# Two-layer trunk: gated FFNs around a pooling, recurrence and attention mixer

A Trainium2 kernel in Tile, and a series of changes to it. Each change is traced through the code, then its result is given.

The kernel keeps a 256-token activation `self.x` in SBUF and runs, for each of two layers, an FFN, a mixer and a second FFN. Weights arrive as 1024-column halves on the SP queue into four `stage` slots, and ScalarE and VectorE split each half into `hi` and `lo` F32R tiles held in five slots per tag. `mm3` then forms each product with these weights from three matmuls into PSUM, where `pg` and `py` hold four one-bank tiles each. In the FFN, four `ys` tiles in `py` accumulate the down projection over all eleven blocks, and `fin` adds them, halved, to `self.x` during the last one. Data dependencies are tracked in traced order, and a tile gives up its slot after its last accessor.

## The inputs

The reference program's inputs, by name, type and shape:

~~~text
x: float32 [1, 256, 1024]
ffn1_norm: float32 [2, 1024]
ffn1_w_gate: float32 [2, 1024, 2816]
ffn1_w_up: float32 [2, 1024, 2816]
ffn1_w_down: float32 [2, 2816, 1024]
mix_norm: float32 [2, 1024]
w_in: float32 [2, 1024, 3072]
q_norm: float32 [2, 8, 64]
k_norm: float32 [2, 8, 64]
rel_bias: float32 [32, 8]
pool_w: float32 [2, 4, 64, 64]
pool_scale: float32 [2, 256]
hgrn_lb_logits: float32 [2, 2, 256]
hgrn_norm: float32 [2, 64]
w_out: float32 [2, 1024, 1024]
ffn2_norm: float32 [2, 1024]
ffn2_w_gate: float32 [2, 1024, 2816]
ffn2_w_up: float32 [2, 1024, 2816]
ffn2_w_down: float32 [2, 2816, 1024]
~~~

## The kernel

This version passes the check below.

~~~python
from contextlib import ExitStack
import numpy as np
import concourse.bass as bass
import concourse.tile as tile
from concourse import mybir
F32 = mybir.dt.float32
F32R = mybir.dt.float32r
U8 = mybir.dt.uint8
AF = mybir.ActivationFunctionType
ALU = mybir.AluOpType
PSUM = bass.MemoryType.PSUM
DRAM = bass.MemoryType.DRAM
P = 128
D = 1024
T = 256
KC = D // P
DFF = 2816
NB = DFF // 256
DEPTH = 2
EPS = 1e-6
NEG = -1e30
LEVELS = (1, 2, 4, 8, 16, 32, 64)
C_GAIN = 0
C_QG = 48
C_KG = 56
C_PS = 64
C_HN = 68
C_LB = 70
C_PW = 78
N_PRM = C_PW + 512
K_ID = 0
K_BO = 128
K_NSEL = 256
K_EPS = 257
K_ONE = 258
K_CNT = 260
N_CST = K_CNT + 512
HALF = 1024
IN_NAMES = ("hq", "zp", "q0", "q1", "k0", "k1", "hi", "v0", "v1", "hg")
TOKEN_MAJOR = ("hi", "v0", "v1")
LOOK = 4
FFN_HALVES = 6 * NB
IN_HALVES = 24
OUT_HALVES = 8
N_HALVES = DEPTH * (2 * FFN_HALVES + IN_HALVES + OUT_HALVES)
class Trunk:
    def __init__(self, ctx, tc, x_in, wall, prm_in, rel_in, cst_in, cst2_in, msk_in, y_out):
        self.tc, self.nc = tc, tc.nc
        self.wall, self.y_out = wall, y_out
        nc = self.nc
        pool = lambda name, bufs=1, **k: ctx.enter_context(tc.tile_pool(name=name, bufs=bufs, **k))
        self.cp = pool("const")
        self.stg = pool("stage", 4)
        self.whl = pool("whl", LOOK + 1)
        self.xp = pool("xp")
        self.wk = pool("wk", 2)
        self.mx = pool("mx")
        self.pg = pool("pg", 4, space=PSUM)
        self.py = pool("py", 4, space=PSUM)
        self.dr = pool("dr", space=DRAM)
        self.stage_t, self.split_t = {}, {}
        self.n_dma = 0
        self.n_split = 0
        self.cur = 0
        self.x = self.cp.tile([P, KC, T], F32, name="x")
        self.prm = self.cp.tile([P, N_PRM], F32, name="prm")
        self.cst = self.cp.tile([P, N_CST], F32, name="cst")
        self.msk = self.cp.tile([P, len(LEVELS), P], U8, name="msk")
        self.ones = self.cp.tile([P, P], F32, name="ones")
        self.bias = self.cp.tile([P, 2, 8, T], F32, name="bias")
        self.reset = self.cp.tile([P, 16, 64], F32, name="reset")
        self.lbc = self.cp.tile([P, 3, 4], F32, name="lbc")
        self.qgs = self.cp.tile([P, 8], F32, name="qgs")
        xr = x_in.rearrange("p (k t) -> p k t", k=KC)
        for j in range(4):
            nc.sync.dma_start(self.x[:, 2 * j:2 * j + 2, :], xr[:, 2 * j:2 * j + 2, :])
        nc.scalar.dma_start(self.prm, prm_in)
        nc.scalar.dma_start(self.cst, cst_in)
        self.feed_dma(0)
        self.ident = self.cst[:, K_ID:K_ID + P]
        self.bones = self.cst[:, K_BO:K_BO + P]
        self.eps = self.cst[:, K_EPS:K_EPS + 1]
        self.one = self.cst[:, K_ONE:K_ONE + 1]
        nc.vector.memset(self.ones, 1.0)
        self.rel_in, self.cst2_in, self.msk_in = rel_in, cst2_in, msk_in
    def feed_dma(self, upto):
        nc = self.nc
        while self.n_dma <= min(upto, N_HALVES - 1):
            t = self.stg.tile([P, HALF], F32, tag="stage", name="stage")
            nc.sync.dma_start(t, self.wall[self.n_dma])
            self.stage_t[self.n_dma] = t
            self.n_dma += 1
    def feed_split(self, upto):
        nc = self.nc
        while self.n_split <= min(upto, N_HALVES - 1):
            i = self.n_split
            self.feed_dma(i)
            st = self.stage_t.pop(i)
            hi = self.whl.tile([P, HALF], F32R, tag="hi", name="whi")
            lo = self.whl.tile([P, HALF], F32R, tag="lo", name="wlo")
            nc.scalar.activation(hi, st, AF.Copy)
            nc.vector.tensor_tensor(lo, st, hi.bitcast(F32), op=ALU.subtract)
            self.split_t[i] = (hi, lo)
            self.n_split += 1
    def ahead(self, i):
        self.feed_dma(i + LOOK + 4)
        self.feed_split(i + LOOK)
    def mm3(self, out, wh, wl, ah, al, start, stop):
        nc = self.nc
        nc.tensor.matmul(out, lhsT=wh, rhs=ah, start=start, stop=False, skip_group_check=True)
        nc.tensor.matmul(out, lhsT=wh, rhs=al, start=False, stop=False, skip_group_check=True)
        nc.tensor.matmul(out, lhsT=wl, rhs=ah, start=False, stop=stop, skip_group_check=True)
    def half(self, i, n):
        hi, lo = self.split_t[i]
        v = lambda t: t.rearrange("p (k c) -> p k c", k=n)
        return v(hi), v(lo)
    def proj_pair(self, i0, accs, mid=None):
        self.ahead(i0)
        ws = [self.half(i0 + n, KC) for n in range(4)]
        order = [(kc, n) for kc in range(4) for n in range(4)] + [(kc, n) for n in range(4) for kc in range(4, KC)]
        for kc, n in order:
            if (kc, n) == (KC - 1, 1) and mid is not None:
                mid()
            wh, wl = ws[n]
            self.mm3(accs[n // 2][:, n % 2, :], wh[:, kc, :], wl[:, kc, :], self.xh[:, kc, :], self.xl[:, kc, :],
                     start=(kc == 0 and n % 2 == 0), stop=(kc == KC - 1 and n % 2 == 1))
    def proj_half(self, i, acc, c):
        self.ahead(i)
        wh, wl = self.half(i, KC)
        for kc in range(KC):
            self.mm3(acc[:, c, :], wh[:, kc, :], wl[:, kc, :], self.xh[:, kc, :], self.xl[:, kc, :],
                     start=(kc == 0 and c == 0), stop=(kc == KC - 1 and c == 1))
    def tok_half(self, i, acc, c):
        self.ahead(i)
        wh, wl = self.half(i, 4)
        for tt in range(2):
            for kk in range(4):
                k = 4 * c + kk
                self.mm3(acc[:, tt, :], self.xh[:, k, tt * P:tt * P + P], self.xl[:, k, tt * P:tt * P + P],
                         wh[:, kk, :], wl[:, kk, :], start=(k == 0 and tt == 0), stop=(k == KC - 1 and tt == 1))
    def down(self, i, ys, ah, al, first, last, post=None):
        for c in range(KC):
            if c % 4 == 0:
                self.ahead(i + c // 4)
                wh, wl = self.half(i + c // 4, 2)
            s = slice(c % 4 * P, c % 4 * P + P)
            for f in range(2):
                self.mm3(ys[c // 2][:, c % 2, :], wh[:, f, s], wl[:, f, s], ah[:, f, :], al[:, f, :],
                         start=(first and c % 2 == 0 and f == 0), stop=(last and f == 1 and c % 2 == 1))
            if post is not None and c % 2 == 1:
                post(c // 2)
    def t2(self, name, dt=F32):
        return self.wk.tile([P, 2, T], dt, tag="t2", name=name, bufs=8)
    def new_xt(self):
        self.xh = self.xp.tile([P, KC, T], F32R, tag="xh", name="xh", bufs=2)
        self.xl = self.xp.tile([P, KC, T], F32R, tag="xl", name="xl", bufs=2)
        self.sf = self.wk.tile([P, T], F32, tag="sf", name="sf", bufs=1)
    def norm_pair(self, stage, j):
        nc = self.nc
        for k in (2 * j, 2 * j + 1):
            g = self.prm[:, C_GAIN + stage * 8 + k:C_GAIN + stage * 8 + k + 1]
            nc.scalar.activation(self.xh[:, k, :], self.x[:, k, :], AF.Copy, scale=g)
            nc.vector.scalar_tensor_tensor(self.xl[:, k, :], self.x[:, k, :], g, self.xh[:, k, :].bitcast(F32),
                                           op0=ALU.mult, op1=ALU.subtract)
        sq = self.t2("sq")
        nc.scalar.activation(sq, self.x[:, 2 * j:2 * j + 2, :], AF.Square)
        if j == 3 and stage % 3 != 2:
            self.tables = self.tc.keep_in_program_order(
                nc.scalar.preload_act_table_set("natural_log_exp_and_others"))
        if j == 0:
            nc.gpsimd.tensor_tensor(self.sf, sq[:, 0, :], sq[:, 1, :], op=ALU.add)
        else:
            nc.gpsimd.tensor_tensor(sq[:, 0, :], sq[:, 0, :], sq[:, 1, :], op=ALU.add)
            nc.gpsimd.tensor_tensor(self.sf, self.sf, sq[:, 0, :], op=ALU.add)
    def rms(self, cols=False):
        nc = self.nc
        n = 2 * T if cols else T
        ps = self.pg.tile([P, 512], F32, tag="g", name="ssq")
        nc.tensor.matmul(ps[:, 0:T], lhsT=self.ones, rhs=self.sf, start=True, stop=not cols, skip_group_check=True)
        if cols:
            for tt in range(2):
                nc.tensor.matmul(ps[:, T + tt * P:T + tt * P + P], lhsT=self.sf[:, tt * P:tt * P + P], rhs=self.ones,
                                 start=False, stop=(tt == 1), skip_group_check=True)
        r = self.wk.tile([P, 512], F32, tag="r", name="r", bufs=1)
        with self.tc.issue_after(self.tables.ins):
            nc.scalar.activation(r[:, 0:n], ps[:, 0:n], AF.Ln, scale=1.0 / D, bias=self.eps)
        nc.scalar.activation(r[:, 0:n], r[:, 0:n], AF.Exp, scale=-0.5)
        self.r = r
    def rb(self):
        return self.r[:, None, 0:T].to_broadcast([P, 2, T])
    def ffn(self, stage, post):
        nc = self.nc
        i0 = self.cur
        seq = []
        for b in range(NB):
            seq += [("g", b), ("u", b)]
            if b:
                seq.append(("d", b - 1))
        seq.append(("d", NB - 1))
        idx = {s: i0 + 2 * n for n, s in enumerate(seq)}
        hs = {}
        ys = None
        for b in range(NB):
            if b == 4 and stage == 0:
                self.setup()
            ga = self.pg.tile([P, 2, T], F32, tag="g", name="ga")
            ua = self.pg.tile([P, 2, T], F32, tag="g", name="ua")
            if b == 0:
                self.proj_pair(idx["g", 0], (ga, ua), mid=self.rms)
            else:
                for c in range(2):
                    self.proj_half(idx["g", b] + c, ga, c)
                for c in range(2):
                    self.proj_half(idx["u", b] + c, ua, c)
            g2 = self.t2("g2")
            u2 = self.t2("u2")
            hh = self.t2("hh", F32R)
            hl = self.t2("hl", F32R)
            nc.vector.tensor_tensor(g2, ga, self.rb(), op=ALU.mult)
            nc.scalar.activation(g2, g2, AF.Silu)
            nc.vector.tensor_tensor(u2, ua, self.rb(), op=ALU.mult)
            nc.vector.tensor_tensor(u2, u2, g2, op=ALU.mult)
            nc.scalar.activation(hh, u2, AF.Copy)
            nc.vector.tensor_tensor(hl, u2, hh.bitcast(F32), op=ALU.subtract)
            hs[b] = (hh, hl)
            if b == 0:
                ys = [self.py.tile([P, 2, T], F32, tag="y", name="ya") for _ in range(4)]
            else:
                self.down(idx["d", b - 1], ys, *hs[b - 1], first=(b == 1), last=False)
        nxt = self.xt_hook(stage)
        def fin(j):
            nc.vector.scalar_tensor_tensor(self.x[:, 2 * j:2 * j + 2, :],
                                           ys[j], 0.5,
                                           self.x[:, 2 * j:2 * j + 2, :], op0=ALU.mult, op1=ALU.add)
            post(j)
        nxt()
        self.down(idx["d", NB - 1], ys, *hs[NB - 1], first=False, last=True, post=fin)
        self.cur = i0 + FFN_HALVES
    def xt_hook(self, stage):
        return self.new_xt if stage < 5 else (lambda: None)
    def out_pair(self, j):
        nc = self.nc
        yr = self.y_out.rearrange("p (k t) -> p k t", k=KC)
        nc.sync.dma_start(yr[:, 2 * j:2 * j + 2, :], self.x[:, 2 * j:2 * j + 2, :])
    def setup(self):
        nc = self.nc
        cst2 = self.mx.tile([32, 1024], F32, tag="dw", name="cst2", bufs=2)
        rel = self.mx.tile([32, 8], F32, tag="rel", name="rel")
        nc.gpsimd.dma_start(cst2, self.cst2_in)
        nc.gpsimd.dma_start(rel, self.rel_in)
        mskf = self.mx.tile([P, len(LEVELS), P], F32, tag="Kp", name="mskf", bufs=2)
        nc.gpsimd.dma_start(mskf, self.msk_in.rearrange("p (l c) -> p l c", c=P))
        nc.vector.tensor_copy(self.msk, mskf)
        ps = self.pg.tile([P, 512], F32, tag="g", name="bps")
        nc.tensor.matmul(ps[0:8, :], lhsT=rel, rhs=cst2[:, 0:512], start=True, stop=True)
        brow = self.mx.tile([8, 512], F32, tag="dw", name="brow", bufs=2)
        nc.vector.tensor_tensor(brow, ps[0:8, :], cst2[0:8, 512:1024], op=ALU.add)
        dr = self.dr.tile([8, 512], F32, name="drow")
        nc.gpsimd.dma_start(dr, brow)
        skew = self.dr.tile([P, 8, 512], F32, name="skew")
        a, b = dr[:, :], skew[:, :, :]
        nc.gpsimd.dma_start(skew, bass.AP(tensor=a.tensor, offset=a.offset, ap=[[0, P], [512, 8], [1, 512]]))
        for qt in range(2):
            src = bass.AP(tensor=b.tensor, offset=b.offset + 255 - 128 * qt, ap=[[8 * 512 - 1, P], [512, 8], [1, 256]])
            nc.gpsimd.dma_start(self.bias[:, qt], src)
        nc.vector.memset(self.reset, 1.0)
        nc.vector.memset(self.reset[:, :, 0:1], 0.0)
        nc.vector.tensor_scalar(self.qgs, self.prm[:, C_QG:C_QG + 8], 0.125, None, op0=ALU.mult)
    def lower_bounds(self):
        nc = self.nc
        l0 = self.prm[:, C_LB:C_LB + 4]
        l1 = self.prm[:, C_LB + 4:C_LB + 8]
        tl = lambda n: self.mx.tile([P, 4], F32, tag="lb" + n, name="lb" + n)
        m, e0, e1, s, lb, z = (tl(n) for n in ("m", "e0", "e1", "s", "lb", "z"))
        nc.vector.tensor_tensor(m, l0, l1, op=ALU.max)
        nc.vector.tensor_tensor(e0, l0, m, op=ALU.subtract)
        nc.vector.tensor_tensor(e1, l1, m, op=ALU.subtract)
        with self.tc.issue_after(self.tables.ins):
            nc.scalar.activation(e0, e0, AF.Exp)
            nc.scalar.activation(e1, e1, AF.Exp)
        nc.vector.tensor_tensor(s, e0, e1, op=ALU.add)
        nc.vector.reciprocal(s, s)
        nc.vector.tensor_tensor(e0, e0, s, op=ALU.mult)
        nc.vector.tensor_tensor(e1, e1, s, op=ALU.mult)
        nc.vector.tensor_tensor(lb, e0, e1, op=ALU.add)
        nc.vector.tensor_tensor(lb, lb, e0, op=ALU.subtract)
        nc.vector.tensor_scalar(e1, lb, -1.0, 1.0, op0=ALU.mult, op1=ALU.add)
        for n, v in ((0, lb), (1, e1)):
            nc.vector.tensor_scalar(z, v, 0.0, NEG, op0=ALU.is_le, op1=ALU.mult)
            nc.vector.tensor_scalar(v, v, 2.0 ** -40, None, op0=ALU.max)
            nc.scalar.activation(v, v, AF.Ln)
            nc.vector.tensor_tensor(self.lbc[:, n, :], v, z, op=ALU.add)
        nc.vector.tensor_tensor(self.lbc[:, 2, :], self.lbc[:, 1, :], self.lbc[:, 0, :], op=ALU.subtract)
    def mixer(self, l):
        nc = self.nc
        mx, pg, py = self.mx, self.pg, self.py
        i0 = self.cur
        o0 = i0 + IN_HALVES
        V = {}
        def tl(tag, shape, dt=F32, **k):
            return mx.tile(shape, dt, tag=tag, name=tag, **k)
        def bank(name):
            return pg.tile([P, 2, T], F32, tag="g", name=name)
        def gates_evac(ga, gb):
            fl = V["fl"] = tl("dw", [P, 4, T], bufs=2)
            nc.vector.tensor_tensor(fl[:, 0:2, :], ga, self.rb(), op=ALU.mult)
            nc.vector.tensor_tensor(fl[:, 2:4, :], gb, self.rb(), op=ALU.mult)
        def gates_a():
            fl = V["fl"]
            ta = V["ta"] = tl("dw", [P, 4, T], bufs=2)
            nc.scalar.activation(ta, fl, AF.Abs)
            nc.scalar.activation(ta, ta, AF.Exp, scale=-1.0)
            nc.scalar.activation(ta, ta, AF.Ln, bias=self.one)
            nc.vector.scalar_tensor_tensor(ta, fl, 0.0, ta, op0=ALU.min, op1=ALU.subtract)
        def gates_b():
            fl, ls = V["fl"], V["ta"]
            k = V["k"] = tl("k", [P, 4, T])
            nc.vector.tensor_tensor(k, ls, fl, op=ALU.subtract)
            if l == 0:
                nc.scalar.activation(k, k, AF.Exp)
                V["gl"] = ls
            else:
                tb = tl("Qp", [P, 4, T], bufs=2)
                for h in range(4):
                    nc.scalar.activation(k[:, h, :], k[:, h, :], AF.Exp, bias=self.lbc[:, 1, h:h + 1])
                    nc.scalar.activation(tb[:, h, :], ls[:, h, :], AF.Abs, bias=self.lbc[:, 2, h:h + 1])
                nc.scalar.activation(tb, tb, AF.Exp, scale=-1.0)
                nc.scalar.activation(tb, tb, AF.Ln, bias=self.one)
                for h in range(4):
                    nc.vector.tensor_scalar(ls[:, h, :], ls[:, h, :], self.lbc[:, 1, h:h + 1], self.lbc[:, 0, h:h + 1],
                                            op0=ALU.add, op1=ALU.max)
                nc.vector.tensor_tensor(ls, ls, tb, op=ALU.add)
                V["gl"] = ls
        def scan():
            S = V["S"] = tl("S", [P, 16, 64])
            Y = V["Y"] = tl("Y", [P, 16, 64])
            fl = lambda t: t.rearrange("p a b -> p (a b)")
            nc.vector.tensor_tensor_scan(fl(S), fl(self.reset), fl(V["gl"]), initial=0.0, op0=ALU.mult, op1=ALU.add)
            nc.vector.scalar_tensor_tensor(fl(Y), fl(V["gl"]), self.cst[:, K_NSEL:K_NSEL + 1], fl(S),
                                           op0=ALU.mult, op1=ALU.add)
            tot = S[:, :, 63].rearrange("p (h s) -> p h s", s=4)
            for nm in ("o64", "o128"):
                V[nm] = tl(nm, [P, 4, 4])
                nc.vector.memset(V[nm], 0.0)
            nc.vector.tensor_scalar(V["o64"][:, :, 0::2], tot[:, :, 0::2], -1.0, None, op0=ALU.mult)
            nc.vector.tensor_scalar(V["o128"][:, :, 1], tot[:, :, 1], -1.0, None, op0=ALU.mult)
            nc.vector.scalar_tensor_tensor(V["o128"][:, :, 0], tot[:, :, 0], -1.0, tot[:, :, 1],
                                           op0=ALU.mult, op1=ALU.subtract)
            nc.vector.tensor_copy(V["o128"][:, :, 3], tot[:, :, 2])
        def hq_evac(acc):
            q = V["q"] = tl("q", [P, 4, T])
            r = self.r[0:64, None, 0:T].to_broadcast([64, 2, T])
            r2 = self.r[64:128, None, 0:T].to_broadcast([64, 2, T])
            nc.vector.tensor_tensor(q[0:64, 0:4:2, :], acc[0:64], r, op=ALU.mult)
            nc.vector.tensor_tensor(q[64:128, 1:4:2, :], acc[64:128], r2, op=ALU.mult)
            nc.scalar.activation(q[64:128, 0:4:2, :], q[0:64, 0:4:2, :], AF.Copy)
            nc.scalar.activation(q[0:64, 1:4:2, :], q[64:128, 1:4:2, :], AF.Copy)
        def lev_w(m):
            S, Y = V["S"], V["Y"]
            W = V["W", m] = tl("dw", [P, 4, T], bufs=2)
            wf = W.rearrange("p h t -> p (h t)")
            if m >= 64:
                off = V["o64" if m == 64 else "o128"].rearrange("p h s -> p (h s)")
                nc.vector.tensor_tensor(wf.rearrange("p (a b) -> p a b", b=64), Y,
                                        off[:, :, None].to_broadcast([P, 16, 64]), op=ALU.add)
            else:
                v = lambda t: t.rearrange("p a b -> p (a b)").rearrange("p (n c) -> p n c", c=2 * m)
                nc.vector.tensor_tensor(wf.rearrange("p (n c) -> p n c", c=2 * m), v(Y),
                                        v(S)[:, :, m - 1:m].to_broadcast([P, 512 // m, 2 * m]), op=ALU.subtract)
            w2 = wf.rearrange("p (n c) -> p n c", c=2 * m)
            nc.scalar.activation(w2[:, :, 0:m], w2[:, :, 0:m], AF.Exp, scale=-1.0)
            nc.scalar.activation(w2[:, :, m:2 * m], w2[:, :, m:2 * m], AF.Exp)
        def lev_qk(m):
            q, k, W = V["q"], V["k"], V["W", m]
            v = lambda t: t.rearrange("p h t -> p (h t)").rearrange("p (n c) -> p n c", c=2 * m)
            if m == 128:
                R = V["R"] = tl("Qp", [P, 4, T], bufs=2)
                nc.gpsimd.tensor_tensor(v(R)[0:64, :, m:], v(q)[0:64, :, m:], v(W)[0:64, :, m:], op=ALU.mult)
                nc.gpsimd.tensor_tensor(v(R)[64:128, :, :m], v(q)[64:128, :, :m], v(W)[64:128, :, :m], op=ALU.mult)
                nc.vector.tensor_tensor(v(R)[0:64, :, :m], v(k)[0:64, :, :m], v(W)[0:64, :, :m], op=ALU.mult)
                nc.vector.tensor_tensor(v(R)[64:128, :, m:], v(k)[64:128, :, m:], v(W)[64:128, :, m:], op=ALU.mult)
                return
            Q = V["Q", m] = tl("Qp", [P, 4, T], bufs=2)
            K = V["K", m] = tl("Kp", [P, 4, T], bufs=2)
            nc.gpsimd.memset(v(K)[0:64, :, m:], 0.0)
            nc.gpsimd.memset(v(K)[64:128, :, :m], 0.0)
            nc.gpsimd.tensor_tensor(Q, q, W, op=ALU.mult)
            nc.vector.tensor_tensor(v(K)[0:64, :, :m], v(k)[0:64, :, :m], v(W)[0:64, :, :m], op=ALU.mult)
            nc.vector.tensor_tensor(v(K)[64:128, :, m:], v(k)[64:128, :, m:], v(W)[64:128, :, m:], op=ALU.mult)
        def lev_mm(m):
            ps = V["ps", m] = [py.tile([P, 4, P], F32, tag="y", name="lev") for _ in range(2)]
            for hb in range(8):
                h, b = divmod(hb, 2)
                s = slice(b * P, b * P + P)
                o = slice((1 - b) * P, (1 - b) * P + P)
                if m == 128:
                    p = slice(0, 64) if b == 0 else slice(64, 128)
                    a, c = V["R"][p, h, s], V["R"][p, h, o]
                elif m == 0:
                    a, c = V["k"][:, h, s], V["q"][:, h, s]
                else:
                    a, c = V["K", m][:, h, s], V["Q", m][:, h, s]
                n = b * 4 + h if m == 128 else hb
                nc.tensor.matmul(ps[n // 4][:, n % 4, :], lhsT=a, rhs=c, start=(n % 4 == 0), stop=(n % 4 == 3),
                                 skip_group_check=True)
        def lev_put(m):
            for n, ps in enumerate(V["ps", m]):
                s = slice(4 * n, 4 * n + 4)
                if m == 0:
                    if n == 0:
                        V["Ad"] = tl("Ad", [P, 8, P])
                    nc.scalar.activation(V["Ad"][:, s], ps, AF.Copy)
                elif m == 128:
                    if n == 0:
                        V["Ao"] = tl("Kp", [P, 8, P], bufs=2)
                    nc.scalar.activation(V["Ao"][:, s], ps, AF.Copy)
                else:
                    mk = self.msk[:, LEVELS.index(m), None, :].to_broadcast([P, 4, P])
                    nc.vector.copy_predicated(V["Ad"][:, s], mk, ps)
        def rec_mm():
            ops = V["ops"] = bank("ops")
            vh = V["vh"]
            for hp in range(2):
                for e in range(2):
                    h = 2 * hp + e
                    for tb in range(2):
                        for n, sb in enumerate((tb, 1 - tb)):
                            A = V["Ad"][:, 2 * h + tb, :] if sb == tb else V["Ao"][:, 4 * sb + h, :]
                            nc.tensor.matmul(ops[e * 64:e * 64 + 64, hp, tb * P:tb * P + P],
                                             lhsT=vh[:, sb, h * 64:h * 64 + 64], rhs=A,
                                             start=(hp == 0 and tb == 0 and n == 0),
                                             stop=(hp == 1 and tb == 1 and n == 1), skip_group_check=True)
        def head_rs(sq, tag):
            ps = pg.tile([P, 512], F32, tag="g", name="hss")
            nc.tensor.matmul(ps, lhsT=self.bones, rhs=sq.rearrange("p a t -> p (a t)"), start=True, stop=True)
            rs = self.t2(tag)
            rf = rs.rearrange("p a t -> p (a t)")
            nc.scalar.activation(rf, ps, AF.Ln, scale=1.0 / 64, bias=self.eps)
            nc.scalar.activation(rf, rf, AF.Exp, scale=-0.5)
            return rs
        def rec_norm():
            ops = V["ops"]
            sq = self.t2("sq")
            nc.scalar.activation(sq, ops, AF.Square)
            rs = head_rs(sq, "rrs")
            nc.vector.tensor_tensor(rs, rs, ops, op=ALU.mult)
            nc.vector.scalar_tensor_tensor(rs, rs, self.prm[:, C_HN + l:C_HN + l + 1], V["hg"],
                                           op0=ALU.mult, op1=ALU.mult)
            nc.scalar.activation(self.yh[:, 2:4, :], rs, AF.Copy)
            nc.vector.tensor_tensor(self.yl[:, 2:4, :], rs, self.yh[:, 2:4, :].bitcast(F32), op=ALU.subtract)
        def hg_evac(acc):
            hg = V["hg"] = tl("hg", [P, 2, T])
            t = self.t2("hgt")
            nc.vector.tensor_tensor(hg, acc, self.rb(), op=ALU.mult)
            nc.scalar.activation(t, hg, AF.Abs)
            nc.scalar.activation(t, t, AF.Exp, scale=-1.0)
            nc.scalar.activation(t, t, AF.Ln, bias=self.one)
            nc.vector.scalar_tensor_tensor(t, hg, 0.0, t, op0=ALU.min, op1=ALU.subtract)
            nc.scalar.activation(t, t, AF.Exp)
            nc.vector.tensor_tensor(hg, hg, t, op=ALU.mult)
        def qk_evac(which, j, acc):
            if "z" + which not in V:
                V["z" + which] = tl("z" + which, [P, 4, T])
            z = V["z" + which]
            nc.vector.tensor_tensor(z[:, 2 * j:2 * j + 2, :], acc, self.rb(), op=ALU.mult)
            sq = V["sq" + which, j] = self.t2("sq")
            nc.scalar.activation(sq, z[:, 2 * j:2 * j + 2, :], AF.Square)
        def qk_norm(which, j):
            z = V["z" + which]
            rs = head_rs(V["sq" + which, j], "qrs")
            for n in range(2):
                t = 2 * j + n
                g = self.qgs[:, 4 * l + t:4 * l + t + 1] if which == "q" else self.prm[:, C_KG + 4 * l + t:C_KG + 4 * l + t + 1]
                nc.vector.scalar_tensor_tensor(z[:, t, :], z[:, t, :], g, rs[:, n, :], op0=ALU.mult, op1=ALU.mult)
        def tok_evac(dst, col, acc):
            for tt in range(2):
                nc.scalar.activation(dst[:, tt, col:col + T], acc[:, tt, :], AF.Copy,
                                     scale=self.r[:, T + tt * P:T + tt * P + 1])
        def att_scores(h):
            j, e = divmod(h, 2)
            p = slice(e * 64, e * 64 + 64)
            sc = bank("sc")
            for qt in range(2):
                nc.tensor.matmul(sc[:, qt, :], lhsT=V["zq"][p, j, qt * P:qt * P + P], rhs=V["zk"][p, j, :],
                                 start=(qt == 0), stop=(qt == 1), skip_group_check=True)
            pt = V["P", h] = self.t2("P")
            st = V["st", h] = tl("st", [P, 8], bufs=3)
            for qt in range(2):
                nc.vector.tensor_tensor_reduce(pt[:, qt, :], sc[:, qt, :], self.bias[:, qt, h, :], scale=1.0,
                                               scalar=-3.0e38, op0=ALU.add, op1=ALU.max, accum_out=st[:, qt:qt + 1])
            nc.vector.tensor_scalar(st[:, 2:4], st[:, 0:2], -1.0, None, op0=ALU.mult)
            for qt in range(2):
                nc.scalar.activation(pt[:, qt, :], pt[:, qt, :], AF.Exp, bias=st[:, 2 + qt:3 + qt],
                                     accum_out=st[:, 4 + qt:5 + qt])
            nc.vector.reciprocal(st[:, 6:8], st[:, 4:6])
            for qt in range(2):
                nc.vector.tensor_scalar(pt[:, qt, :], pt[:, qt, :], st[:, 6 + qt:7 + qt], None, op0=ALU.mult)
        def att_tr(h):
            pt = V["P", h]
            tp = bank("tp")
            for kt in range(2):
                for qt in range(2):
                    nc.tensor.transpose(tp[:, kt, qt * P:qt * P + P], pt[:, qt, kt * P:kt * P + P], self.ident)
            pT = V["PT", h] = self.t2("PT")
            nc.scalar.activation(pT, tp, AF.Copy)
        def att_pv(hp):
            va = V["va"]
            if hp % 2 == 0:
                V["pv"] = bank("pv")
            pv = V["pv"]
            for kt in range(2):
                for e in range(2):
                    h = 2 * hp + e
                    nc.tensor.matmul(pv[e * 64:e * 64 + 64, hp % 2, :], lhsT=va[:, kt, h * 64:h * 64 + 64],
                                     rhs=V["PT", h][:, kt, :], start=(kt == 0 and hp % 2 == 0),
                                     stop=(kt == 1 and hp % 2 == 1), skip_group_check=True)
            if hp % 2 == 1:
                s = slice(4 + hp - 1, 4 + hp + 1)
                nc.scalar.activation(self.yh[:, s, :], pv, AF.Copy)
                nc.vector.tensor_tensor(self.yl[:, s, :], pv, self.yh[:, s, :].bitcast(F32), op=ALU.subtract)
        def zp_evac(acc):
            u = V["u"] = tl("u", [P, 2, T + 32])
            nc.gpsimd.memset(u[:, :, 0:16], 0.0)
            nc.gpsimd.memset(u[:, :, T + 16:T + 32], 0.0)
            nc.vector.tensor_tensor(u[:, :, 16:16 + T], acc, self.rb(), op=ALU.mult)
        def pool_sums():
            u = V["u"]
            s2 = tl("Kp", [P, 2, T + 32], bufs=2)
            s4 = tl("Kp", [P, 2, T + 32], bufs=2)
            s8 = tl("Qp", [P, T + 32], bufs=2)
            add = lambda o, a, b: nc.gpsimd.tensor_tensor(o, a, b, op=ALU.add)
            add(s2[:, :, 1:T + 32], u[:, :, 0:T + 31], u[:, :, 1:T + 32])
            add(s4[:, :, 2:T + 30], s2[:, :, 1:T + 29], s2[:, :, 3:T + 31])
            add(s8[:, 4:T + 28], s4[:, 1, 2:T + 26], s4[:, 1, 6:T + 30])
            add(s4[64:128, 1, 16:16 + T], s8[64:128, 12:12 + T], s8[64:128, 20:20 + T])
            nc.gpsimd.tensor_copy(s4[0:64, 1, 16:16 + T], s8[0:64, 16:16 + T])
            nc.gpsimd.tensor_copy(s4[0:64, 0, 16:16 + T], s2[0:64, 0, 16:16 + T])
            cnt = self.cst[:, K_CNT:K_CNT + 512].rearrange("p (a t) -> p a t", a=2)
            pm = V["pm"] = tl("pm", [P, 2, T])
            nc.gpsimd.tensor_tensor(pm, s4[:, :, 16:16 + T], cnt, op=ALU.mult)
            nc.gpsimd.tensor_tensor(pm, pm, u[:, :, 16:16 + T], op=ALU.subtract)
        def pool_out():
            ps = bank("pps")
            for n in range(2):
                c = C_PW + (2 * l + n) * P
                nc.tensor.matmul(ps[:, n, :], lhsT=self.prm[:, c:c + P], rhs=V["pm"][:, n, :], start=(n == 0),
                                 stop=(n == 1), skip_group_check=True)
            for n in range(2):
                sc = self.prm[:, C_PS + 2 * l + n:C_PS + 2 * l + n + 1]
                nc.scalar.activation(self.yh[:, n, :], ps[:, n, :], AF.Copy, scale=sc)
                nc.vector.scalar_tensor_tensor(self.yl[:, n, :], ps[:, n, :], sc, self.yh[:, n, :].bitcast(F32),
                                               op0=ALU.mult, op1=ALU.subtract)
        ga, gb = bank("ga"), bank("gb")
        self.proj_pair(i0, (ga, gb), mid=lambda: self.rms(cols=True))
        gates_evac(ga, gb)
        if l == 0:
            self.lower_bounds()
        V["va"] = tl("va", [P, 2, 512])
        V["vh"] = tl("vh", [P, 2, T])
        ev = {
            "hq": hq_evac, "zp": zp_evac, "hg": hg_evac,
            "q0": lambda a: qk_evac("q", 0, a), "q1": lambda a: qk_evac("q", 1, a),
            "k0": lambda a: qk_evac("k", 0, a), "k1": lambda a: qk_evac("k", 1, a),
            "hi": lambda a: tok_evac(V["vh"], 0, a),
            "v0": lambda a: tok_evac(V["va"], 0, a), "v1": lambda a: tok_evac(V["va"], T, a),
        }
        plan = self.plan(dict(
            ga=gates_a, gb=gates_b, scan=scan, w=lev_w, qk=lev_qk, mm=lev_mm, put=lev_put, sums=pool_sums,
            qn=lambda w, j: qk_norm(w, j), sc=att_scores, tr=att_tr, pv=att_pv))
        for n, nm in enumerate(IN_NAMES):
            acc = bank(nm)
            for c in range(2):
                one = self.tok_half if nm in TOKEN_MAJOR else self.proj_half
                one(i0 + 4 + 2 * n + c, acc, c)
                if c == 1:
                    ev[nm](acc)
                for f in plan.get(2 * n + c, ()):
                    f()
        self.yh = self.xp.tile([P, KC, T], F32R, tag="xh", name="yh", bufs=2)
        self.yl = self.xp.tile([P, KC, T], F32R, tag="xl", name="yl", bufs=2)
        pool_out()
        for f in plan.get("tail", ()):
            f()
        ys = [py.tile([P, 2, T], F32, tag="y", name="wo") for _ in range(4)]
        rec_mm()
        self.down(o0, ys, self.yh[:, 0:2], self.yl[:, 0:2], first=True, last=False)
        rec_norm()
        self.down(o0 + 2, ys, self.yh[:, 4:6], self.yl[:, 4:6], first=False, last=False)
        self.down(o0 + 4, ys, self.yh[:, 6:8], self.yl[:, 6:8], first=False, last=False)
        yh, yl = self.yh, self.yl
        self.new_xt2 = None
        def fin(j):
            nc.vector.scalar_tensor_tensor(self.x[:, 2 * j:2 * j + 2, :],
                                           ys[j], 1.0,
                                           self.x[:, 2 * j:2 * j + 2, :], op0=ALU.mult, op1=ALU.add)
            self.norm_pair(3 * l + 2, j)
        self.new_xt()
        self.down(o0 + 6, ys, yh[:, 2:4], yl[:, 2:4], first=False, last=True, post=fin)
        self.cur = o0 + OUT_HALVES
    def plan(self, f):
        def lev(m):
            def g():
                f["w"](m)
                f["qk"](m)
            return g
        c = lambda k, *a: (lambda: f[k](*a))
        return {
            1: [c("ga")],
            2: [c("gb")],
            3: [c("scan"), c("sums")],
            4: [lev(1)],
            5: [c("mm", 0), c("put", 0)],
            6: [lev(2), c("qn", "q", 0)],
            7: [c("mm", 1), c("put", 1)],
            8: [lev(4), c("qn", "q", 1)],
            9: [c("mm", 2), c("put", 2)],
            10: [lev(8), c("qn", "k", 0)],
            11: [c("mm", 4), c("put", 4)],
            12: [lev(16), c("qn", "k", 1)],
            13: [c("mm", 8), c("put", 8)],
            14: [lev(32), c("sc", 0)],
            15: [c("mm", 16), c("put", 16), c("sc", 1)],
            16: [lev(64), c("tr", 0), c("sc", 2)],
            17: [c("mm", 32), c("put", 32), c("tr", 1), c("sc", 3)],
            18: [lev(128), c("pv", 0) if False else c("tr", 2)] if False else [lev(128)],
            19: [c("mm", 64), c("put", 64)],
            "tail": [c("mm", 128), c("put", 128)] + [c("pv", 0), c("tr", 2), c("sc", 4), c("tr", 3), c("sc", 5),
                     c("pv", 1), c("tr", 4), c("sc", 6), c("tr", 5), c("sc", 7), c("pv", 2), c("tr", 6), c("tr", 7),
                     c("pv", 3)],
        }
    def body(self):
        nc = self.nc
        self.new_xt()
        for j in range(4):
            self.norm_pair(0, j)
        for l in range(DEPTH):
            self.ffn(3 * l, lambda j, l=l: self.norm_pair(3 * l + 1, j))
            self.mixer(l)
            if l + 1 < DEPTH:
                self.ffn(3 * l + 2, lambda j, l=l: self.norm_pair(3 * l + 3, j))
            else:
                self.ffn(3 * l + 2, self.out_pair)
def trunk_kernel(tc, *aps):
    with ExitStack() as ctx:
        ctx.enter_context(tc.manual_schedule(engines={mybir.EngineType.SP}))
        Trunk(ctx, tc, *aps).body()
def _cols(w):
    n = w.shape[1] // P
    return w.reshape(KC, P, n, P).transpose(2, 1, 0, 3).reshape(n, P, HALF)
def _toks(w):
    n = w.shape[1] // 256
    return w.reshape(2, 4, P, n, 256).transpose(3, 0, 2, 1, 4).reshape(2 * n, P, HALF)
def _rows(w):
    n = w.shape[0] // 256
    return w.reshape(n, 2, P, 2, 512).transpose(0, 3, 2, 1, 4).reshape(2 * n, P, HALF)
def _in_order():
    a = np.arange
    part = lambda o: a(o, o + 256)
    ff, fb = part(2304), part(2560)
    gates = np.concatenate([np.concatenate([ff[64 * h:64 * h + 64], fb[64 * h:64 * h + 64]]) for h in range(4)])
    cols = dict(q0=part(0), q1=part(256), k0=part(512), k1=part(768), v0=part(1024), v1=part(1280), zp=part(1536),
                hq=part(1792), hi=part(2048), hg=part(2816))
    return [("gates", gates)] + [(n, cols[n]) for n in IN_NAMES]
def _out_order():
    a = np.arange
    return np.concatenate([a(512, 768), a(0, 512), a(768, 1024)])
def _pack(inp):
    wall = np.empty((N_HALVES, P, HALF), np.float32)
    n = 0
    def put(a):
        nonlocal n
        wall[n:n + len(a)] = a
        n += len(a)
    for l in range(DEPTH):
        for part in ("ffn1", "mix", "ffn2"):
            if part == "mix":
                for nm, cols in _in_order():
                    put((_toks if nm in TOKEN_MAJOR else _cols)(inp["w_in"][l][:, cols]))
                put(_rows(inp["w_out"][l][_out_order()]))
                continue
            g, u = _cols(inp[part + "_w_gate"][l]), _cols(inp[part + "_w_up"][l])
            d = _rows(inp[part + "_w_down"][l])
            for b in range(NB):
                put(g[2 * b:2 * b + 2])
                put(u[2 * b:2 * b + 2])
                if b:
                    put(d[2 * b - 2:2 * b])
            put(d[2 * NB - 2:])
    prm = np.zeros((P, N_PRM), np.float32)
    for l in range(DEPTH):
        for s, nm in enumerate(("ffn1_norm", "mix_norm", "ffn2_norm")):
            c = C_GAIN + (3 * l + s) * 8
            prm[:, c:c + 8] = inp[nm][l].reshape(8, P).T
        prm[:, C_QG + 4 * l:C_QG + 4 * l + 4] = inp["q_norm"][l].reshape(4, P).T
        prm[:, C_KG + 4 * l:C_KG + 4 * l + 4] = inp["k_norm"][l].reshape(4, P).T
        prm[:, C_PS + 2 * l:C_PS + 2 * l + 2] = inp["pool_scale"][l].reshape(2, P).T
        prm[0:64, C_HN + l] = inp["hgrn_norm"][l]
        prm[64:128, C_HN + l] = inp["hgrn_norm"][l]
        for h in range(4):
            prm[0:64, C_LB + 4 * l + h] = inp["hgrn_lb_logits"][0, l, 64 * h:64 * h + 64]
            prm[64:128, C_LB + 4 * l + h] = inp["hgrn_lb_logits"][1, l, 64 * h:64 * h + 64]
        for n_ in range(2):
            c = C_PW + (2 * l + n_) * P
            prm[0:64, c:c + 64] = inp["pool_w"][l, 2 * n_]
            prm[64:128, c + 64:c + 128] = inp["pool_w"][l, 2 * n_ + 1]
    x = np.ascontiguousarray(inp["x"][0].T.reshape(KC, P, T).transpose(1, 0, 2).reshape(P, KC * T))
    return x, wall, prm
def _constants():
    cst = np.zeros((P, N_CST), np.float32)
    cst[:, K_ID:K_ID + P] = np.eye(P)
    cst[0:64, K_BO:K_BO + 64] = 1.0
    cst[64:128, K_BO + 64:K_BO + 128] = 1.0
    cst[64:128, K_NSEL] = -1.0
    cst[:, K_EPS] = EPS
    cst[:, K_ONE] = 1.0
    t = np.arange(T)
    for g, win in enumerate((2, 4, 8, 16)):
        n = np.clip(t + win - win // 2, 0, T) - np.clip(t - win // 2, 0, T)
        j, e = divmod(g, 2)
        cst[e * 64:e * 64 + 64, K_CNT + j * T:K_CNT + (j + 1) * T] = np.float32(1.0) / n.astype(np.float32)
    rel = np.arange(511) - 255
    n = np.abs(rel)
    large = 8 + (np.log(np.maximum(n, 1) / 8.0) / np.log(128.0) * 8).astype(np.int64)
    buck = np.where(rel > 0, 16, 0) + np.where(n < 8, n, np.minimum(large, 15))
    cnt = (n <= 64).astype(int) + (rel % 4 == 0) + (rel % 16 == 0)
    cst2 = np.zeros((32, 1024), np.float32)
    cst2[buck, np.arange(511)] = 1.0
    cst2[:8, 512:1023] = np.where(cnt > 0, np.log(np.maximum(cnt, 1)), NEG)
    s, t = np.arange(P)[:, None], np.arange(P)[None, :]
    msk = np.stack([((s // (2 * m) == t // (2 * m)) & (s // m != t // m)) for m in LEVELS], 1)
    return cst, cst2, msk.astype(np.float32).reshape(P, len(LEVELS) * P)
def kernel(**inputs):
    import concourse.bacc as bacc
    from concourse.bass_utils import run_bass_kernel_spmd
    inp = {k: np.asarray(v) for k, v in inputs.items()}
    x, wall, prm = _pack(inp)
    cst, cst2, msk = _constants()
    arrays = dict(x_t=x, w_all=wall, params=prm, rel=np.ascontiguousarray(inp["rel_bias"]), cst=cst, cst2=cst2, msk=msk)
    nc = bacc.Bacc("TRN2", target_bir_lowering=False, num_devices=1)
    args = [nc.dram_tensor(n, a.shape, mybir.dt.from_np(a.dtype), kind="ExternalInput").ap() for n, a in arrays.items()]
    args.append(nc.dram_tensor("y_t", (P, KC * T), F32, kind="ExternalOutput").ap())
    with tile.TileContext(nc) as tc:
        trunk_kernel(tc, *args)
    r = run_bass_kernel_spmd(nc, [arrays], core_ids=[0])
    y = r.results[0]["y_t"].reshape(P, KC, T).transpose(2, 1, 0).reshape(1, T, D)
    return np.ascontiguousarray(y)
~~~

## The check

Each version is built for the chip and then run in the instruction-level simulator with its race detector on. The run must end, and the outputs must be finite and agree with the reference within bounds. A version can fail by a data race (a PSUM bank conflict among them), a semaphore race, a deadlock, NaN or inf, wrong values, a read of memory that it has not written, or a refusal by the build. The simulator fills memory that was never written with NaN and refuses most reads of bytes that still belong to an earlier tile. Tile gives a tile its slot at its first write; tiles of one tag take their slots in the order in which the code first writes them, while other ready work may be reordered; a deadlock over slots is found when the kernel is built.

## Change 1, to the kernel above

~~~diff
--- before.py
+++ after.py
@@ -30,10 +30,7 @@
 N_PRM = C_PW + 512
 K_ID = 0
 K_BO = 128
-K_NSEL = 256
-K_EPS = 257
-K_ONE = 258
-K_CNT = 260
+K_CNT = 256
 N_CST = K_CNT + 512
 HALF = 1024
 IN_NAMES = ("hq", "zp", "q0", "q1", "k0", "k1", "hi", "v0", "v1", "hg")
@@ -72,22 +69,29 @@
         self.lbc = self.cp.tile([P, 3, 4], F32, name="lbc")
         self.qgs = self.cp.tile([P, 8], F32, name="qgs")
         xr = x_in.rearrange("p (k t) -> p k t", k=KC)
+        nc.scalar.dma_start(self.prm[:, 0:C_PW], prm_in[:, 0:C_PW])
+        self.feed_dma(0, pieces=2)
         for j in range(4):
             nc.sync.dma_start(self.x[:, 2 * j:2 * j + 2, :], xr[:, 2 * j:2 * j + 2, :])
-        nc.scalar.dma_start(self.prm, prm_in)
-        nc.scalar.dma_start(self.cst, cst_in)
-        self.feed_dma(0)
+        self.feed_dma(2)
+        self.prm_in, self.cst_in = prm_in, cst_in
         self.ident = self.cst[:, K_ID:K_ID + P]
         self.bones = self.cst[:, K_BO:K_BO + P]
-        self.eps = self.cst[:, K_EPS:K_EPS + 1]
-        self.one = self.cst[:, K_ONE:K_ONE + 1]
+        cols = self.cp.tile([P, 4], F32, name="cols")
+        self.eps, self.one, self.nsel = (cols[:, n:n + 1] for n in range(3))
+        nc.vector.memset(self.eps, EPS)
+        nc.vector.memset(self.one, 1.0)
+        nc.vector.memset(self.nsel[0:64], 0.0)
+        nc.vector.memset(self.nsel[64:128], -1.0)
         nc.vector.memset(self.ones, 1.0)
         self.rel_in, self.cst2_in, self.msk_in = rel_in, cst2_in, msk_in
-    def feed_dma(self, upto):
+    def feed_dma(self, upto, pieces=1):
         nc = self.nc
         while self.n_dma <= min(upto, N_HALVES - 1):
             t = self.stg.tile([P, HALF], F32, tag="stage", name="stage")
-            nc.sync.dma_start(t, self.wall[self.n_dma])
+            w = HALF // pieces
+            for q in range(pieces):
+                nc.sync.dma_start(t[:, q * w:q * w + w], self.wall[self.n_dma][:, q * w:q * w + w])
             self.stage_t[self.n_dma] = t
             self.n_dma += 1
     def feed_split(self, upto):
@@ -98,8 +102,10 @@
             st = self.stage_t.pop(i)
             hi = self.whl.tile([P, HALF], F32R, tag="hi", name="whi")
             lo = self.whl.tile([P, HALF], F32R, tag="lo", name="wlo")
-            nc.scalar.activation(hi, st, AF.Copy)
-            nc.vector.tensor_tensor(lo, st, hi.bitcast(F32), op=ALU.subtract)
+            w = HALF if i else HALF // 2
+            for q in range(0, HALF, w):
+                nc.scalar.activation(hi[:, q:q + w], st[:, q:q + w], AF.Copy)
+                nc.vector.tensor_tensor(lo[:, q:q + w], st[:, q:q + w], hi[:, q:q + w].bitcast(F32), op=ALU.subtract)
             self.split_t[i] = (hi, lo)
             self.n_split += 1
     def ahead(self, i):
@@ -205,12 +211,14 @@
                 self.setup()
             ga = self.pg.tile([P, 2, T], F32, tag="g", name="ga")
             ua = self.pg.tile([P, 2, T], F32, tag="g", name="ua")
-            if b == 0:
+            if b == 0 and stage > 0:
                 self.proj_pair(idx["g", 0], (ga, ua), mid=self.rms)
             else:
                 for c in range(2):
                     self.proj_half(idx["g", b] + c, ga, c)
                 for c in range(2):
+                    if b == 0 and c == 1:
+                        self.rms()
                     self.proj_half(idx["u", b] + c, ua, c)
             g2 = self.t2("g2")
             u2 = self.t2("u2")
@@ -244,6 +252,8 @@
         nc.sync.dma_start(yr[:, 2 * j:2 * j + 2, :], self.x[:, 2 * j:2 * j + 2, :])
     def setup(self):
         nc = self.nc
+        nc.gpsimd.dma_start(self.cst, self.cst_in)
+        nc.gpsimd.dma_start(self.prm[:, C_PW:], self.prm_in[:, C_PW:])
         cst2 = self.mx.tile([32, 1024], F32, tag="dw", name="cst2", bufs=2)
         rel = self.mx.tile([32, 8], F32, tag="rel", name="rel")
         nc.gpsimd.dma_start(cst2, self.cst2_in)
@@ -336,7 +346,7 @@
             Y = V["Y"] = tl("Y", [P, 16, 64])
             fl = lambda t: t.rearrange("p a b -> p (a b)")
             nc.vector.tensor_tensor_scan(fl(S), fl(self.reset), fl(V["gl"]), initial=0.0, op0=ALU.mult, op1=ALU.add)
-            nc.vector.scalar_tensor_tensor(fl(Y), fl(V["gl"]), self.cst[:, K_NSEL:K_NSEL + 1], fl(S),
+            nc.vector.scalar_tensor_tensor(fl(Y), fl(V["gl"]), self.nsel, fl(S),
                                            op0=ALU.mult, op1=ALU.add)
             tot = S[:, :, 63].rearrange("p (h s) -> p h s", s=4)
             for nm in ("o64", "o128"):
@@ -631,6 +641,7 @@
     def body(self):
         nc = self.nc
         self.new_xt()
+        self.feed_split(0)
         for j in range(4):
             self.norm_pair(0, j)
         for l in range(DEPTH):
@@ -710,9 +721,6 @@
     cst[:, K_ID:K_ID + P] = np.eye(P)
     cst[0:64, K_BO:K_BO + 64] = 1.0
     cst[64:128, K_BO + 64:K_BO + 128] = 1.0
-    cst[64:128, K_NSEL] = -1.0
-    cst[:, K_EPS] = EPS
-    cst[:, K_ONE] = 1.0
     t = np.arange(T)
     for g, win in enumerate((2, 4, 8, 16)):
         n = np.clip(t + win - win // 2, 0, T) - np.clip(t - win // 2, 0, T)
~~~

The change loads `self.cst` and the `C_PW` part of `self.prm` in `setup`, fills `self.eps`, `self.one` and `self.nsel` by memset, splits the first weight half in pieces, and runs the first block through `proj_half`. Two things are to be checked: whether no instruction reads `self.cst` or `self.prm[:, C_PW:]` before `setup` loads it, and whether the first block's `proj_half` calls find enough `hi` and `lo` slots.

`self.cst` is read through `self.bones` in `head_rs`, `self.ident` in `att_tr` and the `K_CNT` slice in `pool_sums`; `self.prm[:, C_PW:]` is read in `pool_out`. All four functions belong to `mixer`. `body` calls `ffn` for stage 0 first, and its block `b == 4` runs `setup`, so both loads are traced ahead of their readers and the tracked write-then-read dependency orders them. `rms` at `b == 0` takes its bias from `self.eps`, now a memset column, and `norm_pair` reads gains from columns 0 to 47, inside the part that `__init__` loads.

`whl` has `LOOK + 1` = 5 slots for each of `hi` and `lo`. The `proj_half` call for half 0 runs `self.ahead(i)`, which brings the split halves to 0 through 4, five tiles. The call for half 1 requests half 5, which reuses the slot of half 0, and the 24 matmuls of half 0 are already traced and need no later half. Halves 6 and 7 follow 1 and 2 in the same way. `ssq` is the third `g` tile of four slots, after `ga` and `ua`.

Verdict: it passes the check.

Result: the version passed the check.

## Change 2, on top of change 1

~~~diff
--- before.py
+++ after.py
@@ -30,7 +30,10 @@
 N_PRM = C_PW + 512
 K_ID = 0
 K_BO = 128
-K_CNT = 256
+K_NSEL = 256
+K_EPS = 257
+K_ONE = 258
+K_CNT = 260
 N_CST = K_CNT + 512
 HALF = 1024
 IN_NAMES = ("hq", "zp", "q0", "q1", "k0", "k1", "hi", "v0", "v1", "hg")
@@ -77,12 +80,8 @@
         self.prm_in, self.cst_in = prm_in, cst_in
         self.ident = self.cst[:, K_ID:K_ID + P]
         self.bones = self.cst[:, K_BO:K_BO + P]
-        cols = self.cp.tile([P, 4], F32, name="cols")
-        self.eps, self.one, self.nsel = (cols[:, n:n + 1] for n in range(3))
-        nc.vector.memset(self.eps, EPS)
-        nc.vector.memset(self.one, 1.0)
-        nc.vector.memset(self.nsel[0:64], 0.0)
-        nc.vector.memset(self.nsel[64:128], -1.0)
+        self.eps = self.cst[:, K_EPS:K_EPS + 1]
+        self.one = self.cst[:, K_ONE:K_ONE + 1]
         nc.vector.memset(self.ones, 1.0)
         self.rel_in, self.cst2_in, self.msk_in = rel_in, cst2_in, msk_in
     def feed_dma(self, upto, pieces=1):
@@ -346,7 +345,7 @@
             Y = V["Y"] = tl("Y", [P, 16, 64])
             fl = lambda t: t.rearrange("p a b -> p (a b)")
             nc.vector.tensor_tensor_scan(fl(S), fl(self.reset), fl(V["gl"]), initial=0.0, op0=ALU.mult, op1=ALU.add)
-            nc.vector.scalar_tensor_tensor(fl(Y), fl(V["gl"]), self.nsel, fl(S),
+            nc.vector.scalar_tensor_tensor(fl(Y), fl(V["gl"]), self.cst[:, K_NSEL:K_NSEL + 1], fl(S),
                                            op0=ALU.mult, op1=ALU.add)
             tot = S[:, :, 63].rearrange("p (h s) -> p h s", s=4)
             for nm in ("o64", "o128"):
@@ -721,6 +720,9 @@
     cst[:, K_ID:K_ID + P] = np.eye(P)
     cst[0:64, K_BO:K_BO + 64] = 1.0
     cst[64:128, K_BO + 64:K_BO + 128] = 1.0
+    cst[64:128, K_NSEL] = -1.0
+    cst[:, K_EPS] = EPS
+    cst[:, K_ONE] = 1.0
     t = np.arange(T)
     for g, win in enumerate((2, 4, 8, 16)):
         n = np.clip(t + win - win // 2, 0, T) - np.clip(t - win // 2, 0, T)
~~~

The change drops the memset columns and takes `self.eps`, `self.one` and the scan's sign column from `self.cst` again, with the host filling those columns in `_constants`. Two things are to be checked: whether the `K_CNT` slice in `pool_sums` matches the layout that `_constants` packs, and whether the load of `self.cst` in `setup` precedes every read of `self.eps` and `self.one`.

With `K_CNT = 260`, `N_CST` is 772. `pool_sums` slices `self.cst[:, K_CNT:K_CNT + 512]`, columns 260 to 771, and `_constants` fills `K_CNT + j * T` onward for `j` of 0 and 1 with `T = 256`, the same columns. The three single columns 256 to 258 lie between the end of `self.bones` at 255 and that slice. The layouts agree.

`self.cst` is written by `nc.gpsimd.dma_start(self.cst, self.cst_in)` in `setup`, which `ffn` calls in stage 0 when `b == 4`. `self.one` is first read in `gates_a`, inside `mixer`, which follows. `self.eps` is read earlier: at `b == 0`, `self.rms()` is traced between the third and fourth `proj_half`, and its `AF.Ln` activation carries `bias=self.eps`, column 257 of `self.cst`.

Dependencies follow traced order, so this read gets no edge from the load four blocks later; the load is instead held behind the read. The activation therefore takes its bias from bytes that nothing has written. On a chip the bias would be whatever those bytes held, and `r` could be wrong.

Verdict: it reads memory that it has not written, or goes out of bounds.

Result: the version read memory that it had not written, or went out of bounds.

~~~text
RuntimeError: Attempt to read data for sbuf tensor cst_85 (id: 8) accessed memory that's uninitialized
~~~

## Change 3, on top of change 1

~~~diff
--- before.py
+++ after.py
@@ -30,7 +30,10 @@
 N_PRM = C_PW + 512
 K_ID = 0
 K_BO = 128
-K_CNT = 256
+K_NSEL = 256
+K_EPS = 257
+K_ONE = 258
+K_CNT = 260
 N_CST = K_CNT + 512
 HALF = 1024
 IN_NAMES = ("hq", "zp", "q0", "q1", "k0", "k1", "hi", "v0", "v1", "hg")
@@ -346,7 +349,7 @@
             Y = V["Y"] = tl("Y", [P, 16, 64])
             fl = lambda t: t.rearrange("p a b -> p (a b)")
             nc.vector.tensor_tensor_scan(fl(S), fl(self.reset), fl(V["gl"]), initial=0.0, op0=ALU.mult, op1=ALU.add)
-            nc.vector.scalar_tensor_tensor(fl(Y), fl(V["gl"]), self.nsel, fl(S),
+            nc.vector.scalar_tensor_tensor(fl(Y), fl(V["gl"]), self.cst[:, K_NSEL:K_NSEL + 1], fl(S),
                                            op0=ALU.mult, op1=ALU.add)
             tot = S[:, :, 63].rearrange("p (h s) -> p h s", s=4)
             for nm in ("o64", "o128"):
@@ -721,6 +724,9 @@
     cst[:, K_ID:K_ID + P] = np.eye(P)
     cst[0:64, K_BO:K_BO + 64] = 1.0
     cst[64:128, K_BO + 64:K_BO + 128] = 1.0
+    cst[64:128, K_NSEL] = -1.0
+    cst[:, K_EPS] = EPS
+    cst[:, K_ONE] = 1.0
     t = np.arange(T)
     for g, win in enumerate((2, 4, 8, 16)):
         n = np.clip(t + win - win // 2, 0, T) - np.clip(t - win // 2, 0, T)
~~~

The change makes `scan` read its sign column from `self.cst` at `K_NSEL` in place of `self.nsel`, and restores the three constant columns in the host array, which moves `K_CNT`. Two things are to be checked: whether the load of `self.cst` in `setup` precedes the read in `scan`, and whether every slice of `self.cst` agrees with the layout that `_constants` packs.

`setup` contains `nc.gpsimd.dma_start(self.cst, self.cst_in)`, and `ffn` calls it in stage 0 at `b == 4`. `scan` is defined in `mixer` and stands in entry 3 of `plan`; `body` calls `mixer(0)` after `ffn` of stage 0 has been traced whole. The load is thus the earlier access of `self.cst`, and the tracked dependency makes the VectorE instruction wait for it. The stage-0 `rms`, which runs before `setup`, still has `self.eps` from the memset tile `cols`, so it does not touch `self.cst`.

`K_ID` covers columns 0 to 127 and `K_BO` 128 to 255. `K_NSEL`, `K_EPS` and `K_ONE` are 256, 257 and 258, and `K_CNT = 260` runs to 771, with `N_CST` = 772 for both the tile and the host array. `pool_sums` and `_constants` index through the same names. Column 256 is zero in partitions 0 to 63 from `np.zeros` and -1.0 in 64 to 127, the values that the two memsets gave `self.nsel`. `Y` is therefore `S` in the lower half and `S` minus `gl` in the upper.

Verdict: it passes the check.

Result: the version passed the check.

## Change 4, on top of change 1

~~~diff
--- before.py
+++ after.py
@@ -161,13 +161,17 @@
         self.xh = self.xp.tile([P, KC, T], F32R, tag="xh", name="xh", bufs=2)
         self.xl = self.xp.tile([P, KC, T], F32R, tag="xl", name="xl", bufs=2)
         self.sf = self.wk.tile([P, T], F32, tag="sf", name="sf", bufs=1)
-    def norm_pair(self, stage, j):
+    def norm_pair(self, stage, j, squares=True):
         nc = self.nc
         for k in (2 * j, 2 * j + 1):
             g = self.prm[:, C_GAIN + stage * 8 + k:C_GAIN + stage * 8 + k + 1]
             nc.scalar.activation(self.xh[:, k, :], self.x[:, k, :], AF.Copy, scale=g)
             nc.vector.scalar_tensor_tensor(self.xl[:, k, :], self.x[:, k, :], g, self.xh[:, k, :].bitcast(F32),
                                            op0=ALU.mult, op1=ALU.subtract)
+        if squares:
+            self.norm_squares(stage, j)
+    def norm_squares(self, stage, j):
+        nc = self.nc
         sq = self.t2("sq")
         nc.scalar.activation(sq, self.x[:, 2 * j:2 * j + 2, :], AF.Square)
         if j == 3 and stage % 3 != 2:
@@ -208,7 +212,7 @@
         ys = None
         for b in range(NB):
             if b == 4 and stage == 0:
-                self.setup()
+                self.setup(silu)
             ga = self.pg.tile([P, 2, T], F32, tag="g", name="ga")
             ua = self.pg.tile([P, 2, T], F32, tag="g", name="ua")
             if b == 0 and stage > 0:
@@ -225,7 +229,7 @@
             hh = self.t2("hh", F32R)
             hl = self.t2("hl", F32R)
             nc.vector.tensor_tensor(g2, ga, self.rb(), op=ALU.mult)
-            nc.scalar.activation(g2, g2, AF.Silu)
+            silu = nc.scalar.activation(g2, g2, AF.Silu)
             nc.vector.tensor_tensor(u2, ua, self.rb(), op=ALU.mult)
             nc.vector.tensor_tensor(u2, u2, g2, op=ALU.mult)
             nc.scalar.activation(hh, u2, AF.Copy)
@@ -250,16 +254,17 @@
         nc = self.nc
         yr = self.y_out.rearrange("p (k t) -> p k t", k=KC)
         nc.sync.dma_start(yr[:, 2 * j:2 * j + 2, :], self.x[:, 2 * j:2 * j + 2, :])
-    def setup(self):
-        nc = self.nc
-        nc.gpsimd.dma_start(self.cst, self.cst_in)
-        nc.gpsimd.dma_start(self.prm[:, C_PW:], self.prm_in[:, C_PW:])
+    def setup(self, after):
+        nc = self.nc
         cst2 = self.mx.tile([32, 1024], F32, tag="dw", name="cst2", bufs=2)
         rel = self.mx.tile([32, 8], F32, tag="rel", name="rel")
-        nc.gpsimd.dma_start(cst2, self.cst2_in)
-        nc.gpsimd.dma_start(rel, self.rel_in)
         mskf = self.mx.tile([P, len(LEVELS), P], F32, tag="Kp", name="mskf", bufs=2)
-        nc.gpsimd.dma_start(mskf, self.msk_in.rearrange("p (l c) -> p l c", c=P))
+        with self.tc.issue_after(after.ins):
+            nc.scalar.dma_start(cst2, self.cst2_in)
+            nc.scalar.dma_start(rel, self.rel_in)
+            nc.scalar.dma_start(self.cst, self.cst_in)
+            nc.scalar.dma_start(self.prm[:, C_PW:], self.prm_in[:, C_PW:])
+            nc.scalar.dma_start(mskf, self.msk_in.rearrange("p (l c) -> p l c", c=P))
         nc.vector.tensor_copy(self.msk, mskf)
         ps = self.pg.tile([P, 512], F32, tag="g", name="bps")
         nc.tensor.matmul(ps[0:8, :], lhsT=rel, rhs=cst2[:, 0:512], start=True, stop=True)
@@ -641,9 +646,13 @@
     def body(self):
         nc = self.nc
         self.new_xt()
-        self.feed_split(0)
         for j in range(4):
-            self.norm_pair(0, j)
+            if j % 2 == 0:
+                self.feed_split(j // 2)
+            self.norm_pair(0, j, squares=False)
+        self.feed_split(2)
+        for j in range(4):
+            self.norm_squares(0, j)
         for l in range(DEPTH):
             self.ffn(3 * l, lambda j, l=l: self.norm_pair(3 * l + 1, j))
             self.mixer(l)
~~~

The change moves the stage-0 squares into `norm_squares` after all `norm_pair` calls, interleaves the first three `feed_split` calls, and issues `setup`'s input loads from the scalar queue behind a `silu` instruction. Two things are to be checked: whether `silu` is bound and already traced when `setup` orders its loads behind it, and whether all four stage-0 squares are summed into `self.sf` before `rms` reads it.

`silu = nc.scalar.activation(g2, g2, AF.Silu)` runs once per block, and `self.setup(silu)` stands at the top of block 4 in stage 0. The name then holds block 3's activation, already traced. It is a ScalarE instruction and the five loads are issued from `nc.scalar`, so `issue_after` has one engine on both sides. That activation reads `g2`, which VectorE made from `ga` and `r`, and needs nothing from `setup`. The Trainium skill's page on DMA says that only the full completion semaphore shows the data landed; the tracked dependencies supply that wait for `tensor_copy`, the `rel` matmul and, in `mixer`, the readers of `self.cst`.

In `body`, four `norm_pair` calls pass `squares=False`, and a second loop calls `norm_squares(0, j)` for `j` 0 to 3. At `j == 0` GpSimd writes `self.sf`; the three others add to it. `j == 3` also sets `self.tables`. All of this is traced before `ffn`, hence before `rms` reads `self.sf`. The four `sq` tiles fit eight `t2` slots, and `feed_split(2)` fills three of five `hi` slots. Later stages keep `squares=True` and sum inside `norm_pair`.

Verdict: it passes the check.

Result: the version passed the check.
